# A change to a kernel

A Trainium2 kernel in raw Bass. Each change is traced through the code before it is run; then its result is given, and at the end why.

## The inputs

From the reference program:

~~~python
D_MODEL = 1024
BATCH = 1
SEQ = 1024
DEPTH = 1
DEC_BATCH = 1
DEC_SEQ = 512
PAST_LEN = 128
MLA_HEADS = 4
MLA_NOPE = 128
MLA_ROPE = 64
MLA_VDIM = 128
MLA_Q_LORA = 256
MLA_KV_LORA = 128
MLA_WIDTH = MLA_HEADS * MLA_VDIM
MLA_SCALE = (MLA_NOPE + MLA_ROPE) ** -0.5
ROPE_BASE = 10000.0
Q_BLOCK = 128
POOL_WINDOWS = (2, 4, 8, 16)
POOL_GROUPS = len(POOL_WINDOWS)
POOL_WIDTH = D_MODEL // 4
POOL_GROUP_DIM = POOL_WIDTH // POOL_GROUPS
GLA_HEADS = 4
GLA_WIDTH = D_MODEL // 4
GLA_KEY = GLA_WIDTH // 2
GLA_DK = GLA_KEY // GLA_HEADS
GLA_DV = GLA_WIDTH // GLA_HEADS
GLA_GATE_RANK = 16
GLA_GATE_NORM = 16.0
GLA_CHUNK = 64
MIX_WIDTH = MLA_WIDTH + POOL_WIDTH + GLA_WIDTH
NORM_EPS = 1e-6
IN_SIZES = (MLA_Q_LORA, MLA_KV_LORA, MLA_ROPE, MLA_WIDTH,
            POOL_WIDTH, POOL_WIDTH,
            GLA_KEY, GLA_KEY, GLA_WIDTH, GLA_GATE_RANK, GLA_GATE_RANK, GLA_WIDTH)
IN_COLS = sum(IN_SIZES)
IN_SPLITS = tuple(int(v) for v in np.cumsum(IN_SIZES)[:-1])
def setup_inputs(seed: int = 0) -> dict:
    key = jax.random.key(seed)
    ks = jax.random.split(key, 20)
    f32 = jnp.float32
    def nrm(k, shape, fan_in):
        return jax.random.normal(k, shape, f32) * (fan_in ** -0.5)
    def gain(k, shape):
        return 1.0 + 0.02 * jax.random.normal(k, shape, f32)
    return {
        "x_prompt": jax.random.normal(ks[0], (BATCH, SEQ, D_MODEL), f32),
        "x_sample": jax.random.normal(ks[1], (DEC_BATCH, DEC_SEQ, D_MODEL), f32),
        "norm_g": gain(ks[2], (DEPTH, D_MODEL)),
        "w_in": nrm(ks[3], (DEPTH, D_MODEL, IN_COLS), D_MODEL),
        "q_norm_g": gain(ks[4], (DEPTH, MLA_Q_LORA)),
        "w_uq": nrm(ks[5], (DEPTH, MLA_Q_LORA, MLA_HEADS * (MLA_NOPE + MLA_ROPE)), MLA_Q_LORA),
        "kv_norm_g": gain(ks[6], (DEPTH, MLA_KV_LORA)),
        "w_ukv": nrm(ks[7], (DEPTH, MLA_KV_LORA, MLA_HEADS * (MLA_NOPE + MLA_VDIM)), MLA_KV_LORA),
        "w_pool": nrm(ks[8], (DEPTH, POOL_GROUPS, POOL_GROUP_DIM, POOL_GROUP_DIM), POOL_GROUP_DIM),
        "pool_scale": gain(ks[9], (DEPTH, POOL_WIDTH)),
        "gk_up_fwd": nrm(ks[10], (DEPTH, GLA_GATE_RANK, GLA_KEY), GLA_GATE_RANK),
        "gk_bias_fwd": 0.1 * jax.random.normal(ks[11], (DEPTH, GLA_KEY), f32),
        "gk_up_bwd": nrm(ks[12], (DEPTH, GLA_GATE_RANK, GLA_KEY), GLA_GATE_RANK),
        "gk_bias_bwd": 0.1 * jax.random.normal(ks[13], (DEPTH, GLA_KEY), f32),
        "gla_norm_g": gain(ks[14], (DEPTH, GLA_DV)),
        "w_out": nrm(ks[15], (DEPTH, MIX_WIDTH, D_MODEL), MIX_WIDTH),
        "final_norm_g": gain(ks[16], (D_MODEL,)),
    }
def setup_inputs(seed=0):
    import zlib
    import numpy as np
    out = dict(_drawn_inputs(seed))
    spreads = {}
    factors = {'norm_g': 4.099,
     'q_norm_g': 34.569,
     'kv_norm_g': 31.957,
     'pool_scale': 85.51,
     'gk_up_fwd': 2.953,
     'gk_bias_fwd': 34.724,
     'gk_up_bwd': 2.968,
     'gk_bias_bwd': 35.704,
     'gla_norm_g': 200.0,
     'final_norm_g': 23.486}
    for name, (base, spread) in spreads.items():
        noise = np.random.default_rng([zlib.crc32(name.encode()), seed]).standard_normal(out[name].shape)
        drawn = base * np.exp(spread * noise) if base else spread * noise
        out[name] = __import__('jax').numpy.asarray(drawn.astype(out[name].dtype))
    for name, factor in factors.items():
        out[name] = (out[name] * factor).astype(out[name].dtype)
    return out
~~~

## The kernel

This version passes the check below. Parts that the changes do not touch are left out, as marked.

~~~python
from contextlib import ExitStack
import concourse.bass as bass
from concourse import mybir
F32 = mybir.dt.float32
F32R = mybir.dt.float32r
ALU = mybir.AluOpType
ACT = mybir.ActivationFunctionType
AX_X = mybir.AxisListType.X
P = 128
D_MODEL = 1024
SEQS = ((0, 1024), (1024, 512))
NT = 1536
TILES = NT // P
KT = D_MODEL // P
BLK = 512
TB = NT // BLK
EPS = 1e-6
Z_LR, Z_Q, Z_K, Z_V, Z_U, Z_CQ, Z_CKV = 0, 1, 2, 3, 5, 7, 9
# ... lines 19 to 29 left out
Z_AT = 0
# ... lines 31 to 37 left out
    def __init__(self, nc, at, end=SBUF_BYTES):
        self.nc, self.at, self.end = nc, at, end
# ... lines 40 to 44 left out
        at, self.at = self.at, self.at + -(-size // 32) * 32
# ... lines 46 to 57 left out
def phase_project(nc, cx, dram, gates_dram, h_hi, h_lo, z, psum, ident, sums):
    with ExitStack() as mem:
        sb = Region(nc, AFTER_Z + 2 * H_BYTES, SUMS_AT)
        sem = cx.semaphore
# ... lines 62 to 322 left out
        def _(pe):
            def turn(n):
                pe.wait_ge(norm_ready, n + 1)
                for half in range(2):
                    if n:
                        pe.wait_ge(lo_ready, 2 * n - 1 + half)
                    for k in range(4):
                        mm = nc.tensor.transpose(psum[:, 6 + half, k * P:(k + 1) * P],
                                                 x_norm[:, n % 2, (4 * half + k) * P:(4 * half + k + 1) * P],
                                                 ident[:, :])
                    mm.then_inc(turned, 1)
            def project_block(s, tb, tiles=()):
                t = slice(tb * BLK, (tb + 1) * BLK)
                for k in range(KT):
# ... lines 337 to 339 left out
                    mm = product(nc, psum[:, TB * s + tb, :], w_hi[:, s, c], w_lo[:, s, c],
                                 h_hi[:, k, t], h_lo[:, k, t], k == 0, k == KT - 1)
                mm.then_inc(z_done, 1)
# ... lines 343 to 370 left out
DK, DV = 32, 64
# ... lines 372 to 380 left out
def phase_gla(nc, cx, dram, gates_dram, z, psum, ident, sums):
    with ExitStack() as mem:
        sb = Region(nc, AFTER_Z, SUMS_AT)
        sem = cx.semaphore
# ... lines 385 to 741 left out
        def _(pe):
            def turn_values(n):
                if n >= 2:
                    pe.wait_ge(v_taken, 2 * n - 2)
                for a in range(4):
                    t = (2 * n + a // 2) * P
                    mm = nc.tensor.transpose(psum[:, 6 + n % 2, a * P:(a + 1) * P], z[:, Z_V + a % 2, t:t + P], ident[:, :])
                mm.then_inc(v_mm, 1)
            def turn_keys(n):
# ... lines 751 to 755 left out
                for a in range(4):
                    mm = nc.tensor.transpose(psum[:, 6 + n % 2, a * P:(a + 1) * P], k_decayed[:, n % 2, a * P:(a + 1) * P],
                                             ident[:, :])
                mm.then_inc(k_mm, 1)
            def add_up(n):
# ... lines 761 to 764 left out
                for a in range(4):
                    tile = 4 * tb + a
                    for head in range(HEADS):
                        rows = slice(DK * head, DK * (head + 1))
                        for half in range(2):
                            c = 2 * tile + half
                            at = c if d == FWD else CHUNKS - 1 - c
                            mm = nc.tensor.matmul(psum[rows, 3 * d + at // 8, (at % 8) * DV:(at % 8 + 1) * DV],
# ... lines 773 to 775 left out
                mm.then_inc(kv_mm, 1)
            def attend(t):
                u = t // 2
                for j in range(BANKS):
# ... lines 780 to 785 left out
                    for lv in range(2 * j, min(2 * j + 2, LEVELS)):
                        for half in range(2):
# ... lines 788 to 791 left out
                            mm = nc.tensor.matmul(psum[64 * half:64 * half + 64, j, cols]
# ... lines 793 to 795 left out
                    mm.then_inc(attn_mm, 1)
            def output(t):
# ... lines 798 to 804 left out
                for half in range(2):
# ... lines 806 to 808 left out
                    for n in range(1 + len(dirs)):
                        for head in range(HEADS):
# ... lines 811 to 819 left out
                            mm = nc.tensor.matmul(out, weights, moving, start=(n == 0), stop=(n == len(dirs)),
                                                  skip_group_check=True)
                mm.then_inc(o_mm, 1)
# ... lines 823 to 825 left out
            for b in range(TB):
                if b:
                    pe.wait_ge(pool_out, b)
                for m in range(2):
                    mm = nc.tensor.matmul(psum[:, 4 + m, :], w_pool[:, m, :], z[:, Z_U + m, b * BLK:(b + 1) * BLK],
                                          start=True, stop=True)
                mm.then_inc(pool_mm, 1)
# ... lines 833 to 837 left out
                turn_keys(n)
                add_up(n - 1)
            add_up(2 * TB - 1)
            for t in range(TILES + 3):
                b = t // 4 - 1
                if t < TILES:
                    if t == 0:
                        pe.wait_ge(kv_taken, 3)
                    attend(t)
                if t % 4 == 1 and b >= 0:
                    pe.wait_ge(sq_taken, b + 1)
                    if b:
                        pe.wait_ge(mixed, b)
                    for tt in range(4):
                        for pair in range(2):
                            n = pair * 4 + tt
                            mm = nc.tensor.matmul(psum[:, 6, 2 * n:2 * n + 2], o_sq[:, pair, tt * P:(tt + 1) * P],
                                                  head_ones[:, :], start=True, stop=True)
                    mm.then_inc(stats_mm, 1)
                if 0 < t <= TILES:
                    output(t - 1)
                if t % 4 == 2 and b >= 0:
                    pe.wait_ge(rstd_spread, b + 1)
                    for pair in range(2):
                        for tt in range(4):
                            mm = nc.tensor.matmul(psum[:, 6 + pair, tt * P:(tt + 1) * P],
                                                  o_sq[:, pair, tt * P:(tt + 1) * P], ident[:, :], start=True, stop=True)
                    mm.then_inc(spread_mm, 1)
NOPE, ROPE = 128, 64
HALF_ROPE = ROPE // 2
MLA_SCALE = (NOPE + ROPE) ** -0.5
def phase_mla_prepare(nc, cx, dram, rope_dram, z, psum, ident, keep):
    with ExitStack() as mem:
        sem = cx.semaphore
        sb = Region(nc, keep.next_at)
        w_uq_t = sb("p_w_uq_t", [P, HEADS, 2, P])
        w_uk_t = sb("p_w_uk_t", [P, HEADS, P])
        w_v = sb("p_w_v", [P, HEADS * P])
        w_rope = sb("p_w_rope", [P, 2, 2, P])
        w_rope_hi = sb("p_w_rope_hi", [P, 2, 2, P], F32R)
        w_rope_lo = sb("p_w_rope_lo", [P, 2, 2, P], F32R)
        cos = sb("p_cos", [P, NT])
        sin = sb("p_sin", [P, NT])
        big = sb("p_big", [P, NT])
        k_swapped = sb("p_k_swapped", [ROPE, NT])
        over_mixed = Region(nc, MLA_AT, MLA_AT + MLA_BYTES)
        rope_half = {(n, part): over_mixed(f"p_rope{n}{part}", [P, NT], F32R) for n in range(2) for part in ("hi", "lo")}
        over_tokens = Region(nc, keep.tokens_at)
        squares = [Region(nc, keep.w_q_at)("p_squares0", [P, NT])] + \
            [over_tokens(f"p_squares{n}", [P, NT]) for n in (1, 2)]
        turned = [[sb(f"p_turned{slot}{n}", [P, BLK]) for n in range(4)] for slot in range(2)]
        ones = sb("p_ones", [P, 1])
        minus_half = sb("p_minus_half", [P, 1])
        mean_sq = sb("p_mean_sq", [P, 2 * TILES])
        q_gain = sb("p_q_gain", [P, 2])
        kv_gain = sb("p_kv_gain", [P, 1])
        rope_weights_loaded = sem("p_rope_weights_loaded")
        weights_loaded = sem("p_weights_loaded")
        tables_loaded = sem("p_tables_loaded")
        swapped = sem("p_swapped")
        ones_set = sem("p_ones_set")
        sq_ready = sem("p_sq_ready")
        kv_sq_mm = sem("p_kv_sq_mm")
        q_sq_mm = sem("p_q_sq_mm")
        mean_ready = sem("p_mean_ready")
        pool_step = sem("p_pool_step")
        spread_ready = sem("p_spread_ready")
        spread_mm = sem("p_spread_mm")
        w_rope_hi_ready = sem("p_w_rope_hi_ready")
        w_rope_lo_ready = sem("p_w_rope_lo_ready")
        cq_hi_ready = sem("p_cq_hi_ready")
        cq_lo_ready = sem("p_cq_lo_ready")
        w_q_mm = sem("p_w_q_mm")
        w_q_hi_ready = sem("p_w_q_hi_ready")
        w_v_hi_ready = sem("p_w_v_hi_ready")
        late_lo_ready = sem("p_late_lo_ready")
        ckv_ready = sem("p_ckv_ready")
        ckv_hi_ready = sem("p_ckv_hi_ready")
        tokens_mm = sem("p_tokens_mm")
        tokens_hi_ready = sem("p_tokens_hi_ready")
# ... lines 918 to 923 stand in the diff
        rope_hi = sem("p_rope_hi")
        rope_lo = sem("p_rope_lo")
        rope_stored = sem("p_rope_stored")
        cq, ckv = z[:, Z_CQ:Z_CQ + 2, :], z[:, Z_CKV, :]
        KV, Q = 0, 1
        block = mem.enter_context(nc.Block())
        @block.sync
        def _(sp):
            for to, of in ((w_rope[:, :, :, :], dram["w_rope"]), (q_gain[:, :], dram["q_gain"]),
                           (kv_gain[:, :], dram["kv_gain"])):
                sp.dma_start(to, of).then_inc(rope_weights_loaded, 16)
            sp.dma_start(k_swapped[0:HALF_ROPE, :], z[HALF_ROPE:ROPE, Z_LR, :]).then_inc(swapped, 16)
            sp.dma_start(k_swapped[HALF_ROPE:ROPE, :], z[0:HALF_ROPE, Z_LR, :]).then_inc(swapped, 16)
            for to, of in ((cos[:, :], dram["rope_cos"]), (sin[:, :], dram["rope_sin"])):
                sp.dma_start(to, of).then_inc(tables_loaded, 16)
            for to, of in ((w_uq_t[:, :, :, :], dram["w_uq_t"]), (w_uk_t[:, :, :], dram["w_uk_t"]),
                           (w_v[:, :], dram["w_uv"])):
                sp.dma_start(to, of).then_inc(weights_loaded, 16)
            for tb in range(TB):
                t = slice(tb * BLK, (tb + 1) * BLK)
                for n in range(4):
                    part, half = ("hi", "lo")[n // 2], n % 2
                    sp.wait_ge(rope_hi if part == "hi" else rope_lo, 2 * tb + half + 1)
                    sp.dma_start(rope_dram[:, n * HALF_ROPE:(n + 1) * HALF_ROPE, t],
                                 rope_half[half, part][:, t].bitcast(F32)).then_inc(rope_stored, 16)
            sp.wait_ge(k_rope_hi, 1)
            sp.dma_start(keep.k_rope[ROPE:P, :].bitcast(F32), keep.k_rope[0:ROPE, :].bitcast(F32)).then_inc(k_stacked, 16)
            sp.wait_ge(rope_stored, 64 * TB)
            sp.wait_ge(k_stacked, 16)
        @block.gpsimd
        def _(pool):
            nc.gpsimd.memset(ones[:, :], 1.0).then_inc(ones_set, 1)
            nc.gpsimd.memset(minus_half[:, :], -0.5).then_inc(ones_set, 1)
            pool.wait_ge(w_rope_hi_ready, 1)
            nc.gpsimd.tensor_tensor(w_rope_lo[:, :, :, :], w_rope[:, :, :, :], w_rope_hi[:, :, :, :].bitcast(F32),
                                    ALU.subtract).then_inc(w_rope_lo_ready, 1)
            pool.wait_ge(ones_set, 2)
            def invert_root(n):
                of = mean_sq[:, n * TILES:(n + 1) * TILES]
                pool.wait_ge(mean_ready, n + 1)
                nc.gpsimd.tensor_scalar(of, of, EPS, None, ALU.add).then_inc(pool_step, 1)
                pool.wait_ge(pool_step, 2 * n + 1)
                nc.gpsimd.tensor_tensor(of, of, minus_half[:, :].broadcast_to([P, TILES]), ALU.pow).then_inc(pool_step, 1)
            invert_root(KV)
            pool.wait_ge(w_v_hi_ready, 1)
# ... lines 969 to 975 stand in the diff
            nc.gpsimd.tensor_scalar(keep.q_scale[:, :], mean_sq[:, Q * TILES:], MLA_SCALE, None, ALU.mult)\
              .then_inc(late_lo_ready, 1)
            pool.wait_ge(ckv_hi_ready, 1)
            nc.gpsimd.tensor_tensor(keep.ckv_lo[:, :], big[:, :], keep.ckv_hi[:, :].bitcast(F32), ALU.subtract)\
              .then_inc(late_lo_ready, 1)
        @block.scalar
        def _(act):
            nc.scalar.activation(squares[0][:, :], ckv, ACT.Square, scale=P ** -0.5).then_inc(sq_ready, 1)
            act.wait_ge(rope_weights_loaded, 48)
            nc.scalar.activation(w_rope_hi[:, :, :, :], w_rope[:, :, :, :], ACT.Copy).then_inc(w_rope_hi_ready, 1)
            for n in range(2):
                nc.scalar.activation(keep.cq_hi[:, n, :], cq[:, n, :], ACT.Copy, scale=q_gain[:, n:n + 1])\
                  .then_inc(cq_hi_ready, 1)
            act.wait_ge(kv_sq_mm, 1)
            nc.scalar.activation(mean_sq[:, :TILES], psum[:, 6, 0:TILES], ACT.Copy).then_inc(mean_ready, 1)
            for n in range(2):
                nc.scalar.activation(squares[1 + n][:, :], cq[:, n, :], ACT.Square, scale=(2 * P) ** -0.5).then_inc(sq_ready, 1)
            act.wait_ge(pool_step, 2)
            nc.scalar.activation(big[:, :].rearrange("p (a b) -> p a b", b=P),
                                 mean_sq[:, :TILES].unsqueeze(2).broadcast_to([P, TILES, P]), ACT.Copy)\
              .then_inc(spread_ready, 1)
            act.wait_ge(weights_loaded, 48)
            nc.scalar.activation(keep.w_v_hi[:, :], w_v[:, :], ACT.Copy).then_inc(w_v_hi_ready, 1)
            for tb in range(TB):
                t = slice(tb * BLK, (tb + 1) * BLK)
                if tb == 2:
                    act.wait_ge(ckv_ready, 1)
                    nc.scalar.activation(keep.ckv_hi[:, :], big[:, :], ACT.Copy).then_inc(ckv_hi_ready, 1)
                    act.wait_ge(k_step, 4)
                    nc.scalar.activation(keep.k_rope[0:ROPE, :], k_swapped[:, :], ACT.Copy).then_inc(k_rope_hi, 1)
                    act.wait_ge(q_sq_mm, 1)
                    nc.scalar.activation(mean_sq[:, TILES:], psum[:, 7, 0:TILES], ACT.Copy).then_inc(mean_ready, 1)
                for n in range(2):
                    act.wait_ge(rope_turned, 2 * tb + n + 1)
                    nc.scalar.activation(rope_half[n, "hi"][:, t], turned[tb % 2][2 * n][:, :], ACT.Copy).then_inc(rope_hi, 1)
            act.wait_ge(w_q_mm, 1)
            nc.scalar.activation(keep.w_q_hi[:, :, :, :], psum[:, 2:4, :].rearrange("p a (h k c) -> p (a h) k c", k=2, c=P),
                                 ACT.Copy).then_inc(w_q_hi_ready, 1)
            act.wait_ge(tokens_mm, 1)
            nc.scalar.activation(keep.tokens_hi[:, :, :].rearrange("p (a t) d -> p a (t d)", a=TB), psum[:, 4:7, :],
# ... lines 1016 to 1021 stand in the diff
                                               in1=keep.cq_hi[:, n, :].bitcast(F32), op0=ALU.mult, op1=ALU.subtract)\
                  .then_inc(cq_lo_ready, 1)
            def split_rope(tb):
                t = slice(tb * BLK, (tb + 1) * BLK)
                for n in range(2):
                    dve.wait_ge(rope_hi, 2 * tb + n + 1)
                    nc.vector.tensor_tensor(rope_half[n, "lo"][:, t], turned[tb % 2][2 * n][:, :],
                                            rope_half[n, "hi"][:, t].bitcast(F32), ALU.subtract).then_inc(rope_lo, 1)
            dve.wait_ge(swapped, 32)
            dve.wait_ge(tables_loaded, 32)
            k_raw = z[0:ROPE, Z_LR, :]
            nc.vector.tensor_tensor(k_swapped[:, :], k_swapped[:, :], sin[0:ROPE, :], ALU.mult).then_inc(k_step, 1)
            nc.vector.tensor_tensor(k_raw, k_raw, cos[0:ROPE, :], ALU.mult).then_inc(k_step, 1)
            for tb in range(TB):
                t = slice(tb * BLK, (tb + 1) * BLK)
                one, two = psum[:, 2 * (tb % 2), :], psum[:, 2 * (tb % 2) + 1, :]
                parts = turned[tb % 2]
                if tb == 2:
                    dve.wait_ge(spread_mm, 1)
                    nc.vector.scalar_tensor_tensor(out=big[:, :].rearrange("p (a t) -> p a t", a=TB),
                                                   in0=ckv.rearrange("p (a t) -> p a t", a=TB), scalar=kv_gain[:, 0:1],
                                                   in1=psum[:, 4:7, :], op0=ALU.mult, op1=ALU.mult).then_inc(ckv_ready, 1)
                    dve.wait_ge(k_step, 2)
                    for n, op in enumerate((ALU.subtract, ALU.add)):
                        rows = slice(n * HALF_ROPE, (n + 1) * HALF_ROPE)
                        nc.vector.tensor_tensor(k_swapped[rows, :], z[rows, Z_LR, :], k_swapped[rows, :], op).then_inc(k_step, 1)
                dve.wait_ge(rope_mm, tb + 1)
                if tb >= 2:
                    dve.wait_ge(rope_lo, 2 * tb - 2)
                for part, (half, table) in zip(parts, ((one, cos), (two, sin), (two, cos), (one, sin))):
                    nc.vector.tensor_tensor(part[:, :], half, table[:, t], ALU.mult).then_inc(rope_parts, 1)
                if tb:
                    split_rope(tb - 1)
                for n, op in enumerate((ALU.subtract, ALU.add)):
                    dve.wait_ge(rope_parts, 4 * tb + 2 * n + 2)
                    nc.vector.tensor_tensor(parts[2 * n][:, :], parts[2 * n][:, :], parts[2 * n + 1][:, :], op)\
                      .then_inc(rope_turned, 1)
            split_rope(TB - 1)
            dve.wait_ge(w_q_hi_ready, 1)
            nc.vector.tensor_tensor(keep.w_q_lo[:, :, :, :], psum[:, 2:4, :].rearrange("p a (h k c) -> p (a h) k c", k=2, c=P),
                                    keep.w_q_hi[:, :, :, :].bitcast(F32), ALU.subtract).then_inc(late_lo_ready, 1)
            dve.wait_ge(tokens_hi_ready, 1)
            nc.vector.tensor_tensor(keep.tokens_lo[:, :, :].rearrange("p (a t) d -> p a (t d)", a=TB), psum[:, 4:7, :],
                                    keep.tokens_hi[:, :, :].rearrange("p (a t) d -> p a (t d)", a=TB).bitcast(F32),
                                    ALU.subtract).then_inc(late_lo_ready, 1)
        @block.tensor
        def _(pe):
            def sum_squares(n, bank, first, last):
                pe.wait_ge(sq_ready, n + 1)
                for t in range(TILES):
                    mm = nc.tensor.matmul(psum[:, bank, t:t + 1], squares[n][:, t * P:(t + 1) * P], ones[:, :],
                                          start=(first and t == 0), stop=(last and t == TILES - 1), skip_group_check=True)
                return mm
            def rope_queries(tb):
                t = slice(tb * BLK, (tb + 1) * BLK)
                for n in range(2):
                    for k in range(2):
                        mm = product(nc, psum[:, 2 * (tb % 2) + n, :], w_rope_hi[:, n, k, :], w_rope_lo[:, n, k, :],
                                     keep.cq_hi[:, k, t], keep.cq_lo[:, k, t], k == 0, k == 1)
                mm.then_inc(rope_mm, 1)
            pe.wait_ge(ones_set, 2)
            sum_squares(0, 6, True, True).then_inc(kv_sq_mm, 1)
            pe.wait_ge(w_rope_lo_ready, 1)
            pe.wait_ge(cq_lo_ready, 2)
            rope_queries(0)
            rope_queries(1)
            sum_squares(1, 7, True, False)
            pe.wait_ge(spread_ready, 1)
            for t in range(TILES):
                mm = nc.tensor.matmul(psum[:, 4 + t // 4, (t % 4) * P:(t % 4 + 1) * P], big[:, t * P:(t + 1) * P],
                                      ident[:, :], start=True, stop=True)
            mm.then_inc(spread_mm, 1)
            pe.wait_ge(rope_turned, 2)
            rope_queries(2)
            sum_squares(2, 7, False, True).then_inc(q_sq_mm, 1)
            pe.wait_ge(weights_loaded, 48)
            pe.wait_ge(rope_turned, 4)
            for h in range(HEADS):
                for k in range(2):
                    n = 2 * h + k
                    mm = nc.tensor.matmul(psum[:, 2 + n // 4, (n % 4) * P:(n % 4 + 1) * P], w_uq_t[:, h, k, :],
                                          w_uk_t[:, h, :], start=True, stop=True)
            mm.then_inc(w_q_mm, 1)
            pe.wait_ge(ckv_ready, 1)
            for t in range(TILES):
                mm = nc.tensor.transpose(psum[:, 4 + t // 4, (t % 4) * P:(t % 4 + 1) * P], big[:, t * P:(t + 1) * P],
                                         ident[:, :])
            mm.then_inc(tokens_mm, 1)
class MlaKeep:
    def __init__(self, nc):
        low = Region(nc, Z_Q * NT * 4, Z_Q * NT * 4 + 2 * NT * 4)
        high = Region(nc, MLA_AT)
        self.mixed = high("mla_mixed", [P, HEADS, NT])
        self.cq_hi = high("mla_cq_hi", [P, 2, NT], F32R)
        self.cq_lo = high("mla_cq_lo", [P, 2, NT], F32R)
        self.w_q_at = high.at
        self.w_q_hi = high("mla_w_q_hi", [P, HEADS, 2, P], F32R)
        self.w_q_lo = high("mla_w_q_lo", [P, HEADS, 2, P], F32R)
        self.ckv_hi = high("mla_ckv_hi", [P, NT], F32R)
        self.ckv_lo = high("mla_ckv_lo", [P, NT], F32R)
        self.tokens_at = high.at
        self.tokens_hi = high("mla_tokens_hi", [P, TILES, P], F32R)
        self.tokens_lo = high("mla_tokens_lo", [P, TILES, P], F32R)
        self.w_v_hi = high("mla_w_v_hi", [P, HEADS * P], F32R)
        self.w_v_lo = high("mla_w_v_lo", [P, HEADS * P], F32R)
# ... lines 1127 to 1133 stand in the diff
QUERY_TILES = [(f + n, f, count) for f, count in SEQ_TILES for n in range(count)]
STEPS = HEADS * TILES
SLOTS = 3
PAIR = 2 * P
PAIRS = STEPS // 2
TURN_LAG, VALUES_LAG, OUTPUT_LAG, GATHER_LAG = 2, 4, 5, 6
PROJECT_AT = {5: 0, 7: 1, 9: 2}
def turn_order():
    count, tile_end, query_end = 0, {}, {}
    for b in range(TB):
        count += 1
        query_end[0, b] = count
    for m in range(TURN_LAG, STEPS + TURN_LAG):
        if m // TILES + 1 < HEADS and m % TILES in PROJECT_AT:
            count += 1
            query_end[m // TILES + 1, PROJECT_AT[m % TILES]] = count
        count += QUERY_TILES[(m - TURN_LAG) % TILES][2] // 4
        tile_end[m - TURN_LAG] = count
    return tile_end, query_end
TILE_END, QUERY_END = turn_order()
def turned_banks(m):
    count = QUERY_TILES[m % TILES][2] // 4
    return [(n, TILE_END[m] - count + n + 1) for n in range(count)]
def projected_at(m):
    if m // TILES + 1 < HEADS and m % TILES in PROJECT_AT:
        return [(m // TILES + 1, PROJECT_AT[m % TILES])]
    return []
def pair_at(m, lag):
    return [(m - lag) // 2] if (m - lag) % 2 and 0 < m - lag < STEPS else []
def phase_mla_attend(nc, cx, rope_dram, gates_dram, w_out_dram, w_out_loaded, psum, ident, keep):
    with ExitStack() as mem:
        sem = cx.semaphore
        sb = Region(nc, keep.next_at)
        q_rope = keep.low_free("a_q_rope", [P, NT], F32R)
        q_hi = sb("a_q_hi", [P, 2, NT], F32R)
        q_lo = sb("a_q_lo", [P, 2, NT], F32R)
        turned_hi = sb("a_turned_hi", [P, 2, KT, PAIR], F32R)
        turned_lo = sb("a_turned_lo", [P, 2, KT, PAIR], F32R)
        latent_hi = sb("a_latent_hi", [P, 2, PAIR], F32R)
        latent_lo = sb("a_latent_lo", [P, 2, PAIR], F32R)
        top = sb("a_top", [P, STEPS])
        bias = sb("a_bias", [P, STEPS])
        total = sb("a_total", [P, STEPS])
        share = sb("a_share", [P, STEPS])
        latents = Region(nc, Z_CQ * NT * 4, AFTER_Z)
        gate = latents("a_gate", [P, 2, PAIR])
        weights = latents("a_weights", [P, SLOTS, 1024])
        rope_loaded = [sem(f"a_rope_loaded{n}") for n in range(TB)]
        gate_loaded = [sem(f"a_gate_loaded{n}") for n in range(2)]
        scores_done = sem("a_scores_done")
        top_ready = sem("a_top_ready")
        bias_ready = sem("a_bias_ready")
        exp_done = sem("a_exp_done")
        share_ready = sem("a_share_ready")
        turned = sem("a_turned")
        turned_hi_ready = sem("a_turned_hi_ready")
        turned_lo_ready = sem("a_turned_lo_ready")
        values_done = sem("a_values_done")
        latent_hi_ready = sem("a_latent_hi_ready")
        latent_lo_ready = sem("a_latent_lo_ready")
        output_done = sem("a_output_done")
        gate_shared = sem("a_gate_shared")
        gathered = sem("a_gathered")
        block = mem.enter_context(nc.Block())
        @block.sync
        def _(sp):
            def load_rope(h, b):
                t = slice(b * BLK, (b + 1) * BLK)
                sp.dma_start(q_rope[:, t].bitcast(F32), rope_dram[h, :, t]).then_inc(rope_loaded[b], 16)
            for b in range(TB):
                load_rope(0, b)
            for h in range(HEADS):
                for b in range(TB):
                    for p in range(2 * TB * h + 2 * b, 2 * TB * h + 2 * b + 2):
                        if p >= 2:
                            sp.wait_ge(gathered, p - 1)
                        t = (p % (2 * TB)) * PAIR
                        sp.dma_start(gate[:, p % 2, :], gates_dram[h, :, t:t + PAIR]).then_inc(gate_loaded[p % 2], 16)
                    if (h, b) == (HEADS - 1, 1):
                        sp.wait_ge(turned, QUERY_END[HEADS - 1, TB - 1])
# ... lines 1214 to 1242 left out
                    act.wait_ge(values_done, p + 1)
                    nc.scalar.activation(latent_hi[:, p % 2, :], psum[:, 6 + p % 2, :PAIR], ACT.Copy)\
                      .then_inc(latent_hi_ready, 1)
                if 0 <= m - TURN_LAG < STEPS:
                    tile = m - TURN_LAG
                    p = tile // 2
                    if tile % 2 == 0 and p >= 2:
                        act.wait_ge(values_done, p - 1)
                    for n, item in turned_banks(tile):
                        act.wait_ge(turned, item)
                        nc.scalar.activation(turned_hi[:, p % 2, 4 * n:4 * n + 4, (tile % 2) * P:(tile % 2 + 1) * P],
                                             psum[:, 4 + item % 2, :].rearrange("p (k q) -> p k q", k=4),
                                             ACT.Copy).then_inc(turned_hi_ready, 1)
        @block.vector
        def _(dve):
            def project(h, b):
                t = slice(b * BLK, (b + 1) * BLK)
                dve.wait_ge(turned_hi_ready, QUERY_END[h, b])
                nc.vector.tensor_tensor(q_lo[:, h % 2, t], psum[:, 4 + QUERY_END[h, b] % 2, :],
                                        q_hi[:, h % 2, t].bitcast(F32), ALU.subtract).then_inc(turned_lo_ready, 1)
            for b in range(TB):
                project(0, b)
            for m in range(STEPS + GATHER_LAG):
                if m < STEPS:
                    tile, _, count = QUERY_TILES[m % TILES]
                    banks = slice(2 * (m % 2), 2 * (m % 2) + count // 4)
                    dve.wait_ge(scores_done, m + 1)
                    nc.vector.tensor_reduce(top[:, m:m + 1], psum[:, banks, :], mybir.AxisListType.XY, ALU.max)\
                      .then_inc(top_ready, 1)
                    dve.wait_ge(top_ready, m + 1)
                    nc.vector.tensor_scalar(bias[:, m:m + 1], top[:, m:m + 1], keep.q_scale[:, tile:tile + 1], -1.0,
                                            ALU.mult, ALU.mult).then_inc(bias_ready, 1)
                for p in pair_at(m, GATHER_LAG):
                    h, t = p // (2 * TB), (p % (2 * TB)) * PAIR
                    dve.wait_ge(gate_loaded[p % 2], 16 * (p // 2) + 16)
                    dve.wait_ge(output_done, p + 1)
                    nc.vector.tensor_tensor(gate[:, p % 2, :], gate[:, p % 2, :], psum[:, 6 + p % 2, PAIR:], ALU.mult)\
                      .then_inc(gate_shared, 1)
                    dve.wait_ge(gate_shared, p + 1)
                    nc.vector.tensor_tensor(keep.mixed[:, h, t:t + PAIR], psum[:, 6 + p % 2, :PAIR],
                                            gate[:, p % 2, :], ALU.mult).then_inc(gathered, 1)
                for h, b in projected_at(m):
                    project(h, b)
                for p in pair_at(m, VALUES_LAG):
                    dve.wait_ge(latent_hi_ready, p + 1)
                    nc.vector.tensor_tensor(latent_lo[:, p % 2, :], psum[:, 6 + p % 2, :PAIR],
                                            latent_hi[:, p % 2, :].bitcast(F32), ALU.subtract)\
                      .then_inc(latent_lo_ready, 1)
                if 0 <= m - TURN_LAG < STEPS:
                    tile = m - TURN_LAG
                    dve.wait_ge(exp_done, tile + 1)
                    nc.vector.reciprocal(share[:, tile:tile + 1], total[:, tile:tile + 1]).then_inc(share_ready, 1)
                    for n, item in turned_banks(tile):
                        dve.wait_ge(turned_hi_ready, item)
                        at = (slice(None), (tile // 2) % 2, slice(4 * n, 4 * n + 4),
                              slice((tile % 2) * P, (tile % 2 + 1) * P))
                        nc.vector.tensor_tensor(turned_lo[at], psum[:, 4 + item % 2, :].rearrange("p (k q) -> p k q", k=4),
                                                turned_hi[at].bitcast(F32), ALU.subtract).then_inc(turned_lo_ready, 1)
        @block.tensor
        def _(pe):
            def project(h, b):
                item = QUERY_END[h, b]
                if item > 2:
                    pe.wait_ge(turned_lo_ready, item - 2)
                t = slice(b * BLK, (b + 1) * BLK)
                for k in range(2):
                    mm = product(nc, psum[:, 4 + item % 2, :], keep.w_q_hi[:, h, k, :], keep.w_q_lo[:, h, k, :],
                                 keep.cq_hi[:, k, t], keep.cq_lo[:, k, t], k == 0, k == 1)
                mm.then_inc(turned, 1)
            def scores(m):
                h, g = m // TILES, m % TILES
                tile, first, count = QUERY_TILES[g]
                q = slice(tile * P, (tile + 1) * P)
                if g % 4 == 0:
                    pe.wait_ge(rope_loaded[g // 4], 16 * (h + 1))
                    pe.wait_ge(turned_lo_ready, QUERY_END[h, g // 4])
                if m >= 2:
                    pe.wait_ge(exp_done, m - 1)
                for n in range(count // 4):
                    k = slice(first * P + n * BLK, first * P + (n + 1) * BLK)
# ... lines 1323 to 1329 stand in the diff
                for n, item in turned_banks(m):
                    pe.wait_ge(turned_lo_ready, item - 2)
                    for k in range(4):
                        mm = nc.tensor.transpose(psum[:, 4 + item % 2, k * P:(k + 1) * P],
                                                 weights[:, m % SLOTS, (4 * n + k) * P:(4 * n + k + 1) * P], ident[:, :])
                    mm.then_inc(turned, 1)
            def values(p):
                _, first, count = QUERY_TILES[(2 * p) % TILES]
                if p >= 2:
                    pe.wait_ge(gathered, p - 1)
                pe.wait_ge(turned_lo_ready, TILE_END[2 * p + 1])
                for k in range(count):
                    mm = product(nc, psum[:, 6 + p % 2, :PAIR], keep.tokens_hi[:, first + k, :],
                                 keep.tokens_lo[:, first + k, :], turned_hi[:, p % 2, k, :], turned_lo[:, p % 2, k, :],
                                 k == 0, k == count - 1)
                mm.then_inc(values_done, 1)
            def output(p):
                h = p // (2 * TB)
                pe.wait_ge(share_ready, 2 * p + 2)
                pe.wait_ge(latent_lo_ready, p + 1)
                for n in range(2):
                    nc.tensor.matmul(psum[:, 6 + p % 2, PAIR + n * P:PAIR + (n + 1) * P],
                                     share[:, 2 * p + n:2 * p + n + 1].broadcast_to([P, P]), ident[:, :],
                                     start=True, stop=True)
                product(nc, psum[:, 6 + p % 2, :PAIR], keep.w_v_hi[:, h * P:(h + 1) * P], keep.w_v_lo[:, h * P:(h + 1) * P],
                        latent_hi[:, p % 2, :], latent_lo[:, p % 2, :]).then_inc(output_done, 1)
            for b in range(TB):
                project(0, b)
            for m in range(STEPS + GATHER_LAG):
                if m < STEPS:
                    scores(m)
                for h, b in projected_at(m):
                    project(h, b)
                for p in pair_at(m, VALUES_LAG):
                    values(p)
                if 0 <= m - TURN_LAG < STEPS:
                    turn(m - TURN_LAG)
                for p in pair_at(m, OUTPUT_LAG):
                    output(p)
def phase_output(nc, cx, w_loaded, final_g_dram, x_dram, y_dram, z, keep, psum):
    with ExitStack() as mem:
        sem = cx.semaphore
        mla_mixed, w_raw = keep.mixed, keep.w_out
        sb = Region(nc, MLA_AT + MLA_BYTES + KT * D_MODEL * 4)
        w_hi = sb("o_w_hi", [P, KT, D_MODEL], F32R)
        w_lo = sb("o_w_lo", [P, KT, D_MODEL], F32R)
        m_hi = sb("o_m_hi", [P, 2, KT, P], F32R)
        m_lo = sb("o_m_lo", [P, 2, KT, P], F32R)
        y = sb("o_y", [P, 2, D_MODEL])
        low = Region(nc, Z_AT, Z_V * NT * 4)
        g_row = low("o_g_row", [P, D_MODEL])
        x_in = low("o_x_in", [P, 2, D_MODEL])
        squares = Region(nc, Z_CQ * NT * 4, AFTER_Z)("o_squares", [P, 2, D_MODEL])
        mean_sq = sb("o_mean_sq", [P, 2])
        rstd = sb("o_rstd", [P, 2])
        eps = sb("o_eps", [P, 1])
        minus_half = sb("o_minus_half", [P, 1])
        g_loaded = sem("o_g_loaded")
        x_loaded = [sem(f"o_x_loaded{n}") for n in range(2)]
        y_stored = [sem(f"o_y_stored{n}") for n in range(2)]
        w_hi_ready = sem("o_w_hi_ready")
        w_lo_ready = sem("o_w_lo_ready")
        w_lo_pool = sem("o_w_lo_pool")
        half_set = sem("o_half_set")
        m_hi_ready = sem("o_m_hi_ready")
        m_lo_ready = sem("o_m_lo_ready")
        out_mm = sem("o_out_mm")
        summed = sem("o_summed")
        squares_done = sem("o_squares_done")
        eps_added = sem("o_eps_added")
        rstd_ready = sem("o_rstd_ready")
        y_ready = sem("o_y_ready")
        pairs = TILES // 2
        block = mem.enter_context(nc.Block())
        @block.sync
        def _(sp):
            sp.dma_start(g_row[:, :], final_g_dram.partition_broadcast(P)).then_inc(g_loaded, 16)
            for s in range(2):
                sp.dma_start(x_in[:, s, :], x_dram[rows_of(s), :]).then_inc(x_loaded[s], 16)
            with sp.Fori(1, pairs) as i:
# ... lines 1410 to 1515 left out
        def _(pe):
            def multiply(i, s, first):
                n = 2 * i + s
                pe.wait_ge(m_lo_ready, 2 * n + 2)
                for half in range(2):
# ... lines 1521 to 1523 left out
                    for k in range(KT):
# ... lines 1525 to 1529 left out
                        mm = product(nc, psum[:, 2 * s + half, :], m_hi[:, s, k, :], m_lo[:, s, k, :],
                                     w_hi[:, k, cols], w_lo[:, k, cols], k == 0, k == KT - 1)
                    mm.then_inc(out_mm, 1)
# ... lines 1533 to 1558 left out
        keep = MlaKeep(nc)
# ... lines 1560 to 1570 left out
def shape_tables(np):
# ... lines 1572 to 1585 left out
    inverse = (1.0 / ROPE_BASE ** (np.arange(0, ROPE, 2, dtype=np.float32) / np.float32(ROPE))).astype(np.float32)
# ... lines 1587 to 1598 left out
def lay_out(np, inp):
    w_in = inp["w_in"][0]
    columns = np.zeros((D_MODEL, Z_TILES * P), np.float32)
    for tile, start, end, at in IN_COLUMNS:
# ... lines 1603 to 1607 left out
        at = 64 * (g % 2)
        w_pool[at:at + 64, g // 2, at:at + 64] = inp["w_pool"][0, g]
    w_uq = inp["w_uq"][0].reshape(2 * P, HEADS, NOPE + ROPE)
# ... lines 1611 to 1646 left out
~~~

## The check

Each version is built for the chip and then run in the instruction-level simulator with its race detector on. The run must end, and the outputs must be finite and agree with the reference within bounds. A version can fail by a data race, a semaphore race, a deadlock, NaN or inf, wrong values, a read of memory that it has not written, or a refusal by the build. The simulator fills memory that was never written with NaN and refuses most reads of bytes that still belong to an earlier tile.

## Change 1, to the kernel above

~~~diff
--- before.py
+++ after.py
@@ -918,6 +918,7 @@
         k_step = sem("p_k_step")
         k_rope_hi = sem("p_k_rope_hi")
         k_stacked = sem("p_k_stacked")
+        k_rope_padded = sem("p_k_rope_padded")
         rope_mm = sem("p_rope_mm")
         rope_parts = sem("p_rope_parts")
         rope_turned = sem("p_rope_turned")
@@ -969,7 +970,7 @@
             nc.gpsimd.tensor_tensor(keep.w_v_lo[:, :], w_v[:, :], keep.w_v_hi[:, :].bitcast(F32), ALU.subtract)\
               .then_inc(late_lo_ready, 1)
             pool.wait_ge(k_rope_hi, 1)
-            nc.gpsimd.tensor_tensor(keep.k_rope_lo[:, :], k_swapped[:, :], keep.k_rope[0:ROPE, :].bitcast(F32),
+            nc.gpsimd.tensor_tensor(keep.k_rope_lo[0:ROPE, :], k_swapped[:, :], keep.k_rope[0:ROPE, :].bitcast(F32),
                                     ALU.subtract).then_inc(late_lo_ready, 1)
             invert_root(Q)
             pool.wait_ge(pool_step, 4)
@@ -1016,6 +1017,7 @@
                                  ACT.Copy).then_inc(tokens_hi_ready, 1)
         @block.vector
         def _(dve):
+            nc.vector.memset(keep.k_rope_lo[ROPE:P, :].bitcast(F32), 0.0).then_inc(k_rope_padded, 1)
             for n in range(2):
                 dve.wait_ge(cq_hi_ready, n + 1)
                 nc.vector.scalar_tensor_tensor(out=keep.cq_lo[:, n, :], in0=cq[:, n, :], scalar=q_gain[:, n:n + 1],
@@ -1127,7 +1129,7 @@
         self.q_scale = high("mla_q_scale", [P, TILES])
         self.next_at = high.at
         self.k_rope = low("mla_k_rope", [P, NT], F32R)
-        self.k_rope_lo = low("mla_k_rope_lo", [ROPE, NT], F32R)
+        self.k_rope_lo = low("mla_k_rope_lo", [P, NT], F32R)
         self.low_free = Region(nc, Z_AT, Z_Q * NT * 4)
         self.w_out = Region(nc, MLA_AT + MLA_BYTES)("o_w_raw", [P, KT, D_MODEL])
 SEQ_TILES = tuple((t0 // P, n // P) for t0, n in SEQS)
@@ -1323,7 +1325,7 @@
                     out = psum[:, 2 * (m % 2) + n, :]
                     product(nc, out, q_hi[:, h % 2, q], q_lo[:, h % 2, q], keep.ckv_hi[:, k], keep.ckv_lo[:, k], True, False)
                     nc.tensor.matmul(out, q_rope[:, q], keep.k_rope[:, k], start=False, stop=False)
-                    mm = nc.tensor.matmul(out, q_rope[0:ROPE, q], keep.k_rope_lo[:, k], start=False, stop=True)
+                    mm = nc.tensor.matmul(out, q_rope[:, q], keep.k_rope_lo[:, k], start=False, stop=True)
                 mm.then_inc(scores_done, 1)
             def turn(m):
                 pe.wait_ge(exp_done, m + 1)
~~~

### Trace

1. The hunks, in order.
 - A semaphore `k_rope_padded` ("p_k_rope_padded") is added in `phase_mla_prepare`.
 - The GpSimd subtract now writes `keep.k_rope_lo[0:ROPE, :]`, partitions 0 to 63, instead of `[:, :]`.
 - VectorE's first instruction becomes a memset of `keep.k_rope_lo[ROPE:P, :]` as F32, partitions 64 to 127, 1536 columns, incrementing `k_rope_padded`.
 - `k_rope_lo` in `MlaKeep` goes from `[ROPE, NT]` to `[P, NT]`.
 - The last score matmul uses `q_rope[:, q]` instead of `q_rope[0:ROPE, q]`, so K goes from 64 to 128; it targets PSUM banks 2*(m%2)+n.

2. Space. `low = Region(nc, Z_Q * NT * 4, Z_Q * NT * 4 + 2 * NT * 4)` spans bytes 6144 to 18432. `k_rope` takes 1536*4 = 6144 bytes per partition, ending at 12288. `k_rope_lo` takes another 6144, ending at exactly 18432. Bytes per partition do not depend on the number of partitions, so the region fits with zero left, as before.

3. Which bytes are newly owned? They are partitions 64 to 127 at 12288 to 18431, the upper half of z's tile `Z_K` = 2. Does this phase still need them? Its z reads are `Z_CQ` (7, 8), `Z_CKV` (9) and `Z_LR` (0). The scratch tensors start at `MLA_AT`, `keep.w_q_at`, `keep.tokens_at` or `keep.next_at`; none is tile 2. GLA used `Z_K`, but its block closes before this one opens. Some GLA DMA lines are left out, so nothing is claimed about them.

4. Are the zeros and the low part racing each other? The memset covers partitions 64 to 127 and the GpSimd subtract 0 to 63. The bytes are disjoint. The two DMAs to `k_swapped[0:HALF_ROPE, :]` and `k_swapped[HALF_ROPE:ROPE, :]` also share columns on different partitions with no order, so rows are tracked separately.

5. Nobody waits on `k_rope_padded`. Is the memset ordered before the score matmuls? The reader is in `phase_mla_attend`, in another `nc.Block()`. The same handoff carries `keep.w_q_lo` and `keep.tokens_lo`, written by VectorE at the end of its stream with `late_lo_ready`, on which no printed PE line waits. PE's `project(0, b)` reads `keep.w_q_lo` straight away. The memset is the first VectorE instruction and precedes those writes on a FIFO engine. The block boundary that orders them covers it. An unwaited increment cannot satisfy any wait wrongly either, since the semaphore is new and has one incrementer.

6. Values. The store loop puts n=0,1 (hi) at rows 0 to 63 and n=2,3 (lo) at rows 64 to 127 of `rope_dram`; `load_rope` copies all 128 into `q_rope`. With `k_rope` = [k_hi; k_hi], the first matmul gives (q_hi+q_lo)*k_hi. The second formerly gave q_hi*k_lo. Now it gives q_hi*k_lo + q_lo*0, the same sum. Could 0 meet a NaN? Rows 64 to 127 of `q_rope` are finite subtract results and are already read by the preceding matmul.

7. Load order of the wider read. At g=0, 4 and 8, `pe.wait_ge(rope_loaded[g // 4], 16 * (h + 1))` requires the full DMA: for h=0, 16; for h=3, 64. That DMA brings all 128 rows. For m=0, count 8 gives n=0,1, keys 0:512 and 512:1024. For m=8, first=8, count=4, keys 1024:1536. For m=47, g=11, it is again 1024:1536. All are inside NT and fully written by memset plus subtract. A reload of `q_rope` had to await the preceding full-row matmul already; its exact wait is in omitted lines, and `scores_done` still hangs on the same last instruction.

8. Legality. Both matmul operands are F32R, start at partition 0 and have K=128; the output is 512 fp32, one bank. `start=False, stop=True` is unchanged, so accumulation continues in the same group. The memset starts at partition 64, spans 64 partitions, 4-byte aligned. Its F32 bitcast resembles the DMA into `keep.k_rope[ROPE:P, :].bitcast(F32)`, but that is a DMA and this is an engine write. Whether the builder demands F32R-typed producers is something the Trainium skill does not say; zero needs no rounding.

9. VectorE neighbours: the next instruction waits on `cq_hi_ready` and touches `cq_lo`, `cq`, `q_gain` and `cq_hi`, none overlapping. GpSimd's `invert_root(Q)` is unaffected. The semaphore total cannot be formed from the printed lines; it grows by one.

10. No fault follows. The riskiest new access is the 128-row read of `k_rope_lo`, whose upper half has no explicit wait; the boundary between the two `nc.Block()` phases, which already carries `w_q_lo`, closes it. The residual risk is the build's view of the F32 memset feeding an F32R matmul. The version is expected to pass.

Verdict before the run: it passes the check (chance of passing: 85 in 100).

### Result

The version passed the check. It also gave the right result on a Trainium2 chip.

## Why change 1 passed

A near version failed with a data race:

~~~text
RaceCondition: Serialization hazard (Pool instruction with Q7 core 4 writing SBUF partitions 64-79 then Pool instruction with Q7 core 0 writing SBUF partitions 64-79): the earlier instruction is Pool instruction #155 and engine Pool is only synchronized with Pool instructions through #153 when the current instruction issues; two Q7 cores both reading, or both writing, the same 16 SBUF partitions at the same time can corrupt data and hang the Pool engine (seen on trn2 hardware). Make the Pool engine wait for the earlier instruction's completion before it issues the current one.
Earlier instruction:
[cut]
~~~

From that version to this one:

~~~diff
--- before.py
+++ after.py
@@ -956,5 +956,4 @@
             nc.gpsimd.memset(ones[:, :], 1.0).then_inc(ones_set, 1)
             nc.gpsimd.memset(minus_half[:, :], -0.5).then_inc(ones_set, 1)
-            nc.gpsimd.memset(keep.k_rope_lo[ROPE:P, :].bitcast(F32), 0.0).then_inc(k_rope_padded, 1)
             pool.wait_ge(w_rope_hi_ready, 1)
             nc.gpsimd.tensor_tensor(w_rope_lo[:, :, :, :], w_rope[:, :, :, :], w_rope_hi[:, :, :, :].bitcast(F32),
@@ -1019,4 +1018,5 @@
         @block.vector
         def _(dve):
+            nc.vector.memset(keep.k_rope_lo[ROPE:P, :].bitcast(F32), 0.0).then_inc(k_rope_padded, 1)
             for n in range(2):
                 dve.wait_ge(cq_hi_ready, n + 1)
~~~

The new zero fill sits on VectorE: `nc.vector.memset(keep.k_rope_lo[ROPE:P, :].bitcast(F32), 0.0)`. It starts at partition 64, and there it uses no Q7 core. In the near version the same fill was the third Pool memset. Cores count from the operand's start partition, so core 0 writes 64-79 in it. `ones[:, :]` and `minus_half[:, :]` start at 0, so core 4 writes 64-79 in them. The message names exactly that pair of cores. Its Pool #155 is likely the `minus_half` memset, since nothing printed waited between it and the fill (`pool.wait_ge(ones_set, 2)` comes later). The rule comes from the message; the Trainium skill's GPSIMD page adds that consecutive Pool instructions are no barrier between cores.

The printed Pool operands left in this phase start at partition 0, the narrowed `keep.k_rope_lo[0:ROPE, :]` included, so each core keeps its own 16 partitions.

The fill and the subtract touch disjoint partitions. `q_rope` already holds hi rows above lo rows, so the wider matmul adds only q_lo times zero. The reader is in a later `nc.Block()`, the same handoff that `keep.w_q_lo` uses without a printed wait in PE.

The trace in hindsight. The forecast was right. Steps 4 to 6 decided it: disjoint partitions, the handoff between blocks, and the unchanged sum. Recounted: the region is 6144 to 18432 and holds two tensors of 6144 bytes; at m=47, g is 11 with keys 1024 to 1535; the rope wait reaches 64 for h=3.

The gap is the engine choice. Step 9 looked at neighbours but never asked which Q7 core serves partitions 64-79, so the fault of the near version went unexamined.

Step 5 rested on the block boundary, whose code is not printed, and steps 3 and 7 left omitted lines open. Step 8 left the F32 memset before an F32R matmul as a doubt; the result shows that the build accepts it.

To carry over. When a fill or copy that starts at a partition other than 0 is added, check which engine issues it: on Pool, count the Q7 cores from each operand's start partition and look for a completion wait between it and neighbours with another start.
